# A change to a kernel

A Trainium2 kernel in Tile. Each change is traced through the code before it is run; then its result is given, and at the end why.

## The inputs

From the reference program:

~~~python
D_MODEL = 2048
BATCH = 1
SEQ = 512
DEPTH = 1
N_HEADS = 8
HEAD_DIM = 64
V_DIM = 2 * HEAD_DIM
ATTN_WIDTH = N_HEADS * V_DIM
Q_BLOCK = 128
CONV_CH = 1024
CONV_K = 31
D_FF = 5632
FFN_CONV_K = 3
PLE_DIM = 256
EPS = 1e-6
LN_EPS = 1e-5
Q_COLS = N_HEADS * 2 * HEAD_DIM
K_COLS = N_HEADS * 2 * HEAD_DIM
V_COLS = N_HEADS * V_DIM
GLU_COLS = 2 * CONV_CH
GATE_COLS = 2 * D_MODEL
IN_COLS = Q_COLS + K_COLS + V_COLS + GLU_COLS + GATE_COLS
kernel_name = "hybrid_diffattn_conformer_convffn_block"
_first_inputs = setup_inputs
~~~

The reference program's inputs, by name, type and shape:

~~~text
x: float32 [1, 512, 2048]
p: float32 [1, 1, 512, 256]
g_mix: float32 [1, 2048]
w_in: float32 [1, 2048, 9216]
lam_q1: float32 [1, 64]
lam_k1: float32 [1, 64]
lam_q2: float32 [1, 64]
lam_k2: float32 [1, 64]
g_subln: float32 [1, 128]
w_attn_br: float32 [1, 1024, 2048]
conv_w: float32 [1, 31, 1024]
conv_b: float32 [1, 1024]
ln_g: float32 [1, 1024]
ln_b: float32 [1, 1024]
w_conv_br: float32 [1, 1024, 2048]
w_o: float32 [1, 2048, 2048]
g_ffn: float32 [1, 2048]
w_up: float32 [1, 2048, 11264]
ffn_conv_w: float32 [1, 3, 11264]
ffn_conv_b: float32 [1, 11264]
w_down: float32 [1, 5632, 2048]
g_ple: float32 [1, 2048]
w_ple_gate: float32 [1, 2048, 2048]
w_ple_proj: float32 [1, 256, 2048]
g_final: float32 [2048]
~~~

## The kernel

This version passes the check below.

~~~python
from contextlib import ExitStack
import numpy as np
import concourse.bacc as bacc
import concourse.bass as bass
import concourse.tile as tile
from concourse import mybir
from concourse.bass_utils import run_bass_kernel_spmd
from concourse.masks import make_identity
F32 = mybir.dt.float32
F32R = mybir.dt.float32r
AF = mybir.ActivationFunctionType
ALU = mybir.AluOpType
AX = mybir.AxisListType
P = 128
S = 512
D = 2048
KD = D // P
NH = 8
CC = 1024
KC = CC // P
CK = 31
DFF = 5632
KF = DFF // P
PLE = 256
EPS = 1e-6
LN_EPS = 1e-5
LAM_INIT = 0.8 - 0.6
AHEAD = 16.0
OUTS = [[2 * g, 2 * g + 1, 2 * g + 8, 2 * g + 9] for g in range(4)]
PARTS = [12, 12, 12, 8]
H = S // 2
LEFT, RIGHT = slice(0, H), slice(H, S)
ORDER = [1, 5, 6, 2, 7, 3, 4]
CUTS = [5, 1, 2, 6, 7, 3, 4]
ALL, TOK_A, TOK_B = slice(0, S), slice(0, 256), slice(256, S)
CB = 6
KEPT = 4
WARM = 8
OUT = [2, 4, 4, 4, 2]
SLOTS = 75
RAWS = 7
C_GFFN, C_GPLE, C_GFIN = 0, 16, 32
C_CW = 48
C_CB = C_CW + KC * CK
C_LG = C_CB + KC
C_LB = C_LG + KC
C_FW = C_LB + KC
C_FB = C_FW + 2 * KF * 3
C_GS = C_FB + 2 * KF
C_LAM = C_GS + 1
NPAR = C_LAM + 256
class Group:
    def __init__(self, w, rhs, evict, tok=False, before=None, ns=ALL, keep=None):
        self.ns = ns
        self.w, self.rhs, self.evict, self.tok, self.before = w, rhs, evict, tok, before
        self.n = w.shape[0]
        self.nm = w.shape[3] // P
        self.keep = keep
class Pair:
    n = 7
    def __init__(self, w, rhs, evict, before=None, after=None):
        self.w, self.rhs, self.evict, self.before, self.after = w, rhs, evict, before, after
        self.kh = w.shape[2]
        self.raw, self.cut, self.ps, self.c = {}, {}, {}, {}
class Kernel:
    def __init__(self, tc, ctx, t):
        self.tc, self.nc, self.t = tc, tc.nc, t
        pool = lambda name, bufs, **k: ctx.enter_context(tc.tile_pool(name=name, bufs=bufs, **k))
        self.const = pool("const", 1)
        self.slots = pool("slots", SLOTS)
        self.wraw = pool("wraw", RAWS)
        self.whi = pool("whi", 4)
        self.wlo = pool("wlo", 4)
        self.small = pool("small", 4)
        self.mm = pool("mm", 5, space=bass.MemoryType.PSUM)
        self.aux = pool("aux", 3, space=bass.MemoryType.PSUM)
        self.dram = pool("dram", 1, space=bass.MemoryType.DRAM)
        self.bg = []
    def A(self, dt=F32):
        return self.slots.tile([P, S], dt, tag="a", name="a")
    def X(self):
        return self.aux.tile([P, S], F32, tag="x", name="x")
    def sm(self, n=4, tag="s"):
        return self.small.tile([P, n], F32, tag=tag + str(n), name="sm")
    def D(self, name):
        return self.dram.tile([P, S], F32, tag=name, name=name)
    def load(self, out, in_):
        self.tc.keep_in_program_order(self.nc.sync.dma_start(out=out, in_=in_))
    def add_bg(self, gen, rate=1):
        self.bg.append((gen, rate))
        return gen
    def pump(self):
        for item in list(self.bg):
            gen, rate = item
            for _ in range(rate):
                try:
                    next(gen)
                except StopIteration:
                    self.bg.remove(item)
                    break
    def drain(self, gen):
        for item in list(self.bg):
            if item[0] is gen:
                for _ in gen:
                    pass
                if item in self.bg:
                    self.bg.remove(item)
    def split(self, src, scale=None):
        nc = self.nc
        hi, lo = self.A(F32R), self.A(F32R)
        if scale is None:
            nc.scalar.activation(hi, src, AF.Copy)
            nc.vector.tensor_tensor(lo, src, hi.bitcast(F32), op=ALU.subtract)
        else:
            nc.scalar.activation(hi, src, AF.Copy, scale=scale)
            nc.vector.scalar_tensor_tensor(lo, src, scale, hi.bitcast(F32), op0=ALU.mult, op1=ALU.subtract)
        return hi, lo
    def operands(self, T, q, b1, b2):
        nc = self.nc
        def put(p, src, sign=1.0):
            t = T[p][q] = self.A(F32R)
            if sign == 1.0:
                nc.scalar.activation(t[:, LEFT], src, AF.Copy)
                nc.vector.tensor_tensor(t[:, RIGHT], src, t.bitcast(F32)[:, LEFT], op=ALU.subtract)
            else:
                nc.scalar.activation(t[:, LEFT], src, AF.Copy, scale=sign)
                nc.vector.scalar_tensor_tensor(t[:, RIGHT], src, sign, t.bitcast(F32)[:, LEFT], op0=ALU.mult, op1=ALU.subtract)
        u, v = self.A(), self.A()
        nc.vector.tensor_tensor(u[:, LEFT], b1[:, LEFT], b1[:, RIGHT], op=ALU.subtract)
        nc.vector.tensor_tensor(v[:, LEFT], u[:, LEFT], b2[:, RIGHT], op=ALU.add)
        nc.vector.tensor_tensor(u[:, RIGHT], b2[:, RIGHT], b1[:, RIGHT], op=ALU.subtract)
        nc.vector.tensor_tensor(v[:, RIGHT], v[:, LEFT], b2[:, LEFT], op=ALU.subtract)
        put(1, b1[:, LEFT])
        yield
        put(2, b2[:, LEFT])
        yield
        put(6, v[:, LEFT], -1.0)
        yield
        put(5, u[:, LEFT])
        yield
        put(7, u[:, RIGHT])
        yield
        put(3, b2[:, RIGHT])
        yield
        put(4, v[:, RIGHT])
        yield
    def ones_times(self, parts):
        ps = self.X()
        for n, x in enumerate(parts):
            ins = self.nc.tensor.matmul(ps, lhsT=self.onesr, rhs=x, start=n == 0, stop=n == 1)
            if n == 0:
                self.tc.keep_in_program_order(ins)
        return ps
    def colsum(self, acc):
        nc = self.nc
        parts = self.split(acc)
        yield from self.rest(2)
        ps, d, ss = self.ones_times(parts), self.A(), self.sm()
        for j in range(4):
            nc.vector.tensor_tensor(d[:, j * P:(j + 1) * P], ps[:, j * P:(j + 1) * P], self.ident, op=ALU.mult)
        nc.vector.tensor_reduce(ss, d.rearrange("p (a b) -> p a b", a=4), axis=AX.X, op=ALU.add)
        return ss
    def rest(self, n):
        for _ in range(n):
            yield
    def colsum_now(self, acc, js):
        nc = self.nc
        ps = self.X()
        for n, j in enumerate(js):
            nc.tensor.matmul(ps[:, n:n + 1], lhsT=acc[:, j * P:(j + 1) * P], rhs=self.ones[:, 0:1], start=True, stop=True)
        return ps[:, 0:len(js)]
    def rsqrt(self, ss, scale, eps, n=4):
        nc = self.nc
        v, r, a, r2 = (self.sm(n) for _ in range(4))
        nc.vector.tensor_scalar(v, ss, scale, eps, op0=ALU.mult, op1=ALU.add)
        nc.gpsimd.tensor_tensor(r, v, self.mhalf[:, :n], op=ALU.pow)
        nc.vector.scalar_tensor_tensor(a, v, -0.5, r, op0=ALU.mult, op1=ALU.mult)
        nc.vector.tensor_tensor(a, a, r, op=ALU.mult)
        nc.vector.scalar_tensor_tensor(r2, a, 1.5, r, op0=ALU.add, op1=ALU.mult)
        return r2
    def diag(self, r, n):
        nc = self.nc
        d = self.A()
        for j in range(n):
            nc.vector.tensor_scalar(d[:, j * P:(j + 1) * P], self.ident, r[:, j:j + 1], None, op0=ALU.mult)
        return d
    def bcast(self, r, n=4):
        parts = self.split(self.diag(r, 4))
        yield from self.rest(n)
        b = self.A()
        self.nc.scalar.activation(b, self.ones_times(parts), AF.Copy)
        return b
    def bcast_now(self, r, n):
        d, ps = self.diag(r, n), self.X()
        self.nc.tensor.matmul(ps[:, :n * P], lhsT=self.ones, rhs=d[:, :n * P], start=True, stop=True)
        return ps
    def square_add(self, src, acc):
        nc = self.nc
        if acc is None:
            acc = self.A()
            nc.scalar.activation(acc, src, AF.Square)
        else:
            q = self.A()
            nc.scalar.activation(q, src, AF.Square)
            nc.vector.tensor_tensor(acc, acc, q, op=ALU.add)
        return acc
    def run(self, groups):
        nc = self.nc
        chunks = [(g, c) for g in groups for c in range(g.n)]
        raws, preps, tiles = {}, {}, {}
        begun, new = set(), []
        work = [g.kh * 0.347 if isinstance(g, Pair) else 1.36 * g.nm for g, _ in chunks]
        def cut(hi, lo, w):
            nc.scalar.activation(hi, w, AF.Copy)
            nc.vector.tensor_tensor(lo, w, hi.bitcast(F32), op=ALU.subtract)
        def dma(i, kks=(slice(0, 2),)):
            if i < len(chunks):
                g, c = chunks[i]
                if isinstance(g, Pair):
                    h = {5: 2, 1: 0, 2: 1, 4: 3}.get(CUTS[c])
                    if h is not None:
                        g.raw[h] = self.wraw.tile([P, g.kh, P], F32, tag="w", name="wraw")
                        self.load(out=g.raw[h], in_=g.w[h])
                    return
                if i not in raws:
                    raws[i] = self.wraw.tile([P, 2, S], F32, tag="w", name="wraw")
                for kk in kks:
                    self.load(out=raws[i][:, kk, :g.nm * P], in_=g.w[c][:, kk])
        def loads(i):
            t, j = 0.0, i + 1
            while j < len(chunks) and t < AHEAD and j < i + 7:
                if j not in begun:
                    begun.add(j)
                    new.append(j)
                    dma(j)
                t += work[j]
                j += 1
        def add(g, to, h):
            nc.gpsimd.dma_start(out=g.raw[to], in_=g.w[h], accum_op=ALU.add)
        firsts = []
        def sums():
            while firsts:
                add(firsts.pop(), 2, 3)
            firsts.extend(chunks[j][0] for j in new if isinstance(chunks[j][0], Pair) and chunks[j][1] == 0)
            new.clear()
        def prep(i, kks=(slice(0, 2),)):
            if i >= len(chunks):
                return
            g, c = chunks[i]
            if isinstance(g, Pair):
                hi = self.whi.tile([P, g.kh, P], F32R, tag="w", name="whi")
                lo = self.wlo.tile([P, g.kh, P], F32R, tag="w", name="wlo")
                p = CUTS[c]
                while c == 0 and (firsts or new):
                    sums()
                cut(hi, lo, g.raw[{5: 2, 6: 2, 3: 2, 1: 0, 7: 0, 2: 1, 4: 3}[p]])
                g.cut[p] = hi, lo
                if p in (5, 1, 6):
                    add(g, *{5: (2, 0), 1: (0, 2), 6: (2, 1)}[p])
                return
            raw = raws[i]
            n = g.nm * P
            if g.keep is not None and c < KEPT:
                preps[i] = [self.A(F32R) for _ in range(2)], [self.A(F32R) for _ in range(2)]
                for hi, lo, w in zip(*preps[i], (raw[:, 0], raw[:, 1])):
                    cut(hi, lo, w)
                return
            if i not in preps:
                tiles[i] = (self.whi.tile([P, 2, S], F32R, tag="w", name="whi"),
                            self.wlo.tile([P, 2, S], F32R, tag="w", name="wlo"))
                preps[i] = [[x[:, kk] for kk in range(2)] for x in tiles[i]]
            hi, lo = tiles[i]
            for kk in kks:
                cut(hi[:, kk, :n], lo[:, kk, :n], raw[:, kk, :n])
        loadx = self.start(dma, prep)
        begun.update(range(3))
        cuts = 1
        for i, (g, c) in enumerate(chunks):
            for _ in range(2):
                next(loadx, None)
            sums()
            loads(i)
            while cuts < min(i + (3 if isinstance(g, Pair) else 2), len(chunks) - 1):
                cuts += 1
                prep(cuts)
            raws.pop(i, None)
            tiles.pop(i, None)
            if c == 0 and g.before:
                g.before()
            if isinstance(g, Pair):
                self.pair_step(g, c)
                self.pump()
                continue
            if c == 0:
                g.ps = [self.mm.tile([P, S], F32, tag="m", name="m") for _ in range(g.nm)]
            wh, wl = preps.pop(i)
            if g.keep is not None:
                g.keep.append((wh, wl))
            for kk in range(2):
                k = 2 * c + kk
                st, sp = k == 0, k == 2 * g.n - 1
                for m in range(g.nm):
                    self.products(g, m, k, wh[kk], wl[kk], st, sp)
            if c == g.n - 1:
                g.evict(g.ps)
            self.pump()
        g = self.again
        for m in range(g.nm):
            g.ps[m] = self.mm.tile([P, S], F32, tag="m", name="m")
            for k in range(2 * g.n):
                wh, wl = g.keep[k // 2]
                self.products(g, m, k, wh[k % 2], wl[k % 2], k == 0, k == 2 * g.n - 1)
                if k % 4 == 3:
                    self.pump()
            g.evict(m, g.ps[m])
    def pair_step(self, g, c):
        nc, p = self.nc, ORDER[c]
        name = {1: "b", 6: "b", 7: "b", 4: "b", 2: "a", 5: "c", 3: "c"}[p]
        new = name not in g.ps
        if new:
            g.ps[name] = self.mm.tile([P, S], F32, tag="m", name="m")
        ps = g.ps[name]
        hi, lo = g.cut.pop(p)
        for k in range(g.kh):
            t = g.rhs(p, k)
            nc.tensor.matmul(ps, lhsT=hi[:, k], rhs=t, start=new and k == 0, stop=False, skip_group_check=True)
            nc.tensor.matmul(ps[:, LEFT], lhsT=lo[:, k], rhs=t[:, LEFT], start=False, stop=k == g.kh - 1, skip_group_check=True)
        if p in (1, 6, 5, 4):
            x = g.c[p] = self.A()
            nc.scalar.activation(x, ps, AF.Copy)
        elif p == 2:
            nc.vector.tensor_tensor(g.c[1], ps, g.c[1], op=ALU.add)
        elif p == 7:
            nc.vector.tensor_tensor(g.c[5], ps, g.c[5], op=ALU.add)
        else:
            nc.vector.tensor_tensor(g.c[6], ps, g.c[6], op=ALU.add)
        if p == 4:
            g.evict(g.c[1], g.c[6], g.c[4], g.c[5])
        if g.after:
            g.after(c)
    def products(self, g, m, k, wh, wl, first, last):
        nc = self.nc
        xh, xl = g.rhs(k)
        ms = slice(m * P, (m + 1) * P)
        if g.tok:
            a = ((xh[:, ms], wh), (xh[:, ms], wl), (xl[:, ms], wh))
        else:
            a = ((wh[:, ms], xh[:, g.ns]), (wh[:, ms], xl[:, g.ns]), (wl[:, ms], xh[:, g.ns]))
        out = g.ps[m] if g.tok else g.ps[m][:, :g.ns.stop - g.ns.start]
        for n, (l, r) in enumerate(a):
            nc.tensor.matmul(out, lhsT=l, rhs=r, start=first and n == 0, stop=last and n == 2)
    def start(self, dma, prep):
        nc, t = self.nc, self.t
        gm = self.const.tile([P, KD], F32, name="gm")
        nc.scalar.dma_start(out=gm, in_=t["g_mix"])
        warm = self.const.tile([P, 1], F32, name="warm")
        nc.vector.memset(warm, 0.0)
        nc.scalar.activation(warm, warm, AF.Exp)
        z, ps = self.A(F32R), self.X()
        nc.vector.memset(z.bitcast(F32), 0.0)
        for _ in range(WARM):
            nc.tensor.matmul(ps, lhsT=z[:, :P], rhs=z, start=True, stop=True)
        self.xs, xr = [], []
        def load(k):
            xr.append(self.A())
            self.load(out=xr[k], in_=t["xT"][:, k, :])
            self.xs.append(self.split(xr[k], gm[:, k:k + 1]))
        def rest():
            for k in range(4, KD):
                load(k)
                yield
        for kk in range(2):
            load(kk)
            dma(0, [kk])
            prep(0, [kk])
        for k in range(2, 4):
            load(k)
        for i in range(1, 3):
            dma(i)
            if i < 2:
                prep(i)
        self.ident = self.const.tile([P, P], F32, name="ident")
        make_identity(nc, self.ident)
        self.ones = self.const.tile([P, P], F32, name="ones")
        nc.gpsimd.memset(self.ones, 1.0)
        self.onesr = self.const.tile([P, P], F32R, name="onesr")
        nc.vector.tensor_copy(self.onesr, self.ones)
        self.mhalf = self.const.tile([P, 4], F32, name="mhalf")
        nc.gpsimd.memset(self.mhalf, -0.5)
        self.par = self.const.tile([P, NPAR], F32, name="par")
        def stats():
            acc = None
            for k in range(KD):
                while len(xr) <= k:
                    yield
                if k == 8:
                    self.constants()
                acc = self.square_add(xr[k], acc)
                xr[k] = None
                if k < 6 or k % 2:
                    yield
            ss = yield from self.colsum(acc)
            self.r1 = self.rsqrt(ss, 1.0 / D, EPS)
            self.rb1 = yield from self.bcast(self.r1)
        self.g_stats = self.add_bg(stats())
        return rest()
    def constants(self):
        nc, t = self.nc, self.t
        self.load(out=self.par, in_=t["par"])
        self.dist = self.const.tile([P, S], F32, name="dist")
        nc.gpsimd.iota(self.dist, pattern=[[-1, S]], base=384, channel_multiplier=1, allow_small_or_imprecise_dtypes=True)
        nc.gpsimd.affine_select(out=self.dist, in_=self.dist, pattern=[[-1, S]], compare_op=ALU.is_ge, fill=1e37, base=384, channel_multiplier=1)
        lp, ls = self.const.tile([P, 128], F32, name="lamp"), self.sm(2)
        for c in range(2):
            o = C_LAM + 128 * c
            nc.vector.tensor_tensor(lp[:, 64 * c:64 * c + 64], self.par[:, o:o + 64], self.par[:, o + 64:o + 128], op=ALU.mult)
        nc.vector.tensor_reduce(ls, lp.rearrange("p (a b) -> p a b", a=2), axis=AX.X, op=ALU.add)
        le = self.sm(2)
        nc.scalar.activation(le, ls, AF.Exp)
        self.nlam = self.const.tile([P, 1], F32, name="nlam")
        nc.vector.tensor_tensor(self.nlam, le[:, 1:2], le[:, 0:1], op=ALU.subtract)
        nc.vector.tensor_scalar(self.nlam, self.nlam, -LAM_INIT, None, op0=ALU.add)
        self.gsub = self.const.tile([P, 1], F32, name="gsub")
        nc.vector.tensor_scalar(self.gsub, self.col(C_GS), 1.0 - LAM_INIT, None, op0=ALU.mult)
    def col(self, c):
        return self.par[:, c:c + 1]
    def attention(self):
        nc = self.nc
        units = [(h, i) for h in range(NH) for i in range(4)]
        live = {}
        def scores(h, i):
            q, (kh, kl) = self.q[h], self.k[h]
            w = (i + 1) * P
            if i == 0:
                bias = self.A()
                nc.scalar.activation(bias, self.dist, AF.Copy, scale=-8.0 * 2.0 ** -(h + 1))
                live[h] = bias, self.sm(4, "ss"), self.A()
            bias = live[h][0]
            nm, sums, rc = self.sm(2, "nm"), self.sm(2, "su"), self.sm(2, "rc")
            es = []
            for c in range(2):
                s = self.X()
                n = max(w, 256)
                nc.tensor.matmul(s[:, :n], lhsT=q[c][:, i * P:(i + 1) * P], rhs=kh[c][:, :n], start=True, stop=False)
                nc.tensor.matmul(s[:, :n], lhsT=q[c][:, i * P:(i + 1) * P], rhs=kl[c][:, :n], start=False, stop=True)
                e = self.A()
                nc.vector.tensor_tensor_reduce(out=e[:, :w], in0=s[:, :w], in1=bias[:, 384 - i * P:S], scale=-0.125, scalar=3.0e38,
                                               op0=ALU.add, op1=ALU.min, accum_out=nm[:, c:c + 1])
                nc.scalar.activation(e[:, :w], e[:, :w], AF.Exp, scale=-1.0, bias=nm[:, c:c + 1], accum_out=sums[:, c:c + 1])
                es.append(e)
            nc.vector.reciprocal(rc, sums)
            nc.vector.tensor_tensor(rc[:, 1:2], rc[:, 1:2], self.nlam, op=ALU.mult)
            nc.vector.tensor_scalar(es[0][:, :w], es[0][:, :w], rc[:, 0:1], None, op0=ALU.mult)
            nc.vector.scalar_tensor_tensor(es[0][:, :w], es[1][:, :w], rc[:, 1:2], es[0][:, :w], op0=ALU.mult, op1=ALU.add)
            live[h, i] = es[0]
        def transposes(h, i):
            a = live.pop((h, i))
            w = (i + 1) * P
            ps, at = self.X(), self.A()
            for b in range(i + 1):
                nc.tensor.transpose(out=ps[:, b * P:(b + 1) * P], in_=a[:, b * P:(b + 1) * P], identity=self.ident)
            nc.scalar.activation(at[:, :w], ps[:, :w], AF.Copy)
            live[h, i] = at
        def values(h, i):
            at = live.pop((h, i))
            ps = self.X()
            hv = slice((h % 4) * P, (h % 4 + 1) * P)
            for b in range(i + 1):
                nc.tensor.matmul(ps[:, :P], lhsT=at[:, b * P:(b + 1) * P], rhs=self.v[h // 4][b][:, hv], start=b == 0, stop=b == i)
            _, ss, o = live[h]
            oi = o[:, i * P:(i + 1) * P]
            nc.scalar.activation(oi, ps[:, :P], AF.Copy)
            sq = self.small.tile([P, P], F32, tag="sq", name="sq")
            nc.scalar.activation(sq, oi, AF.Square, accum_out=ss[:, i:i + 1])
        def finish(h):
            _, ss, o = live.pop(h)
            r = self.rsqrt(ss, 1.0 / P, EPS)
            for i in range(4):
                oi = o[:, i * P:(i + 1) * P]
                nc.vector.tensor_scalar(oi, oi, r[:, i:i + 1], None, op0=ALU.mult)
            yield
            ps, of = self.X(), self.A()
            for i in range(4):
                nc.tensor.transpose(out=ps[:, i * P:(i + 1) * P], in_=o[:, i * P:(i + 1) * P], identity=self.ident)
            nc.scalar.activation(of, ps, AF.Copy, scale=self.gsub)
            self.os[h] = self.split(of)
        fin = []
        n = step = 0
        pend = []
        while n < len(units) or pend or fin:
            for f in list(fin):
                try:
                    next(f)
                except StopIteration:
                    fin.remove(f)
            for p in list(pend):
                age = step - p[0]
                if age == 2:
                    transposes(*p[1])
                if age == 4:
                    values(*p[1])
                    pend.remove(p)
                    if p[1][1] == 3:
                        fin.append(finish(p[1][0]))
            if n < len(units) and units[n][0] in self.q:
                scores(*units[n])
                pend.append((step, units[n]))
                n += 1
            step += 1
            yield
    def conv(self):
        nc = self.nc
        ys = []
        for ct in range(KC):
            while ct not in self.us:
                yield
            u, y = self.us.pop(ct), self.A()
            w = C_CW + ct * CK
            nc.scalar.activation(y, u, AF.Identity, scale=self.col(w + CK - 1), bias=self.col(C_CB + ct))
            for k in range(CK - 2, -1, -1):
                s = CK - 1 - k
                nc.vector.scalar_tensor_tensor(y[:, s:], u[:, :S - s], self.col(w + k), y[:, s:], op0=ALU.mult, op1=ALU.add)
                yield
            ys.append(y)
        acc = self.A()
        nc.vector.tensor_tensor(acc, ys[0], ys[1], op=ALU.add)
        for y in ys[2:]:
            nc.vector.tensor_tensor(acc, acc, y, op=ALU.add)
            yield
        ss = yield from self.colsum(acc)
        mu = self.sm()
        nc.vector.tensor_scalar(mu, ss, 1.0 / CC, None, op0=ALU.mult)
        mb = yield from self.bcast(mu, CB)
        yield
        acc = None
        for y in ys:
            nc.vector.tensor_tensor(y, y, mb, op=ALU.subtract)
            acc = self.square_add(y, acc)
            yield
            yield
        ss = yield from self.colsum(acc)
        rb = yield from self.bcast(self.rsqrt(ss, 1.0 / CC, LN_EPS), CB)
        yield
        for ct, y in enumerate(ys):
            nc.vector.scalar_tensor_tensor(y, y, self.col(C_LG + ct), rb, op0=ALU.mult, op1=ALU.mult)
            sg = self.A()
            nc.scalar.activation(sg, y, AF.Sigmoid, bias=self.col(C_LB + ct))
            nc.vector.scalar_tensor_tensor(y, y, self.col(C_LB + ct), sg, op0=ALU.add, op1=ALU.mult)
            yield
            yield
            self.cs[ct] = self.split(y)
            yield
            yield
    def build(self):
        nc, t = self.nc, self.t
        wi = t["w_in"]
        groups = []
        self.q, self.k, self.v = {}, {}, {}
        self.os, self.us, self.cs = {}, {}, {}
        rhs_x = lambda k: self.xs[k]
        def ev_v(half):
            def f(ps):
                vs = [self.A() for _ in ps]
                if half == 0:
                    for v, p in zip(vs, ps):
                        nc.scalar.activation(v, p, AF.Copy)
                else:
                    scale_v(vs, ps)
                self.v[half] = vs
            return f
        def scale_v(vs, src):
            for tb in range(4):
                nc.vector.tensor_scalar(vs[tb], src[tb], self.r1[:, tb:tb + 1], None, op0=ALU.mult)
        def scaled(ps, rb):
            a = self.A()
            nc.vector.tensor_tensor(a, ps, rb, op=ALU.mult)
            return a
        def ev_qk(h0):
            def f(ps):
                if h0 == 0:
                    self.drain(self.g_stats)
                    scale_v(self.v[0], self.v[0])
                z = [scaled(p, self.rb1) for p in ps]
                self.add_bg(heads(h0, z))
            return f
        def heads(h0, z):
            top, bot = slice(0, 64), slice(64, P)
            parts = []
            for j in range(2):
                q, k = z[j], z[2 + j]
                sq, kh, kl = ([self.A(F32R) for _ in range(2)] for _ in range(3))
                ql = self.A(F32R)
                for c, r in enumerate((top, bot)):
                    nc.scalar.activation(sq[c][r], q[r], AF.Copy)
                    nc.vector.tensor_tensor(ql[r], q[r], sq[c].bitcast(F32)[r], op=ALU.subtract)
                    nc.scalar.activation(kh[c][r], k[r], AF.Copy)
                    nc.vector.tensor_tensor(kl[c][r], k[r], kh[c].bitcast(F32)[r], op=ALU.subtract)
                parts.append((sq, kh, kl, ql))
                yield
            yield
            for sq, kh, kl, ql in parts:
                for c, (r, o) in enumerate(((top, bot), (bot, top))):
                    for dst, src in ((sq[c], ql), (kh[c], kh[c]), (kl[c], kl[c])):
                        self.load(out=dst.bitcast(F32)[o], in_=src.bitcast(F32)[r])
            yield
            yield
            for j, (sq, kh, kl, ql) in enumerate(parts):
                self.k[h0 + j] = kh, kl
                self.q[h0 + j] = sq
        order = [("v", 0), ("qk", 0), ("qk", 2), ("v", 1), ("qk", 4), ("qk", 6)]
        for gi, (kind, a) in enumerate(order):
            if kind == "v":
                groups.append(Group(wi[gi], rhs_x, ev_v(a), tok=True))
            else:
                groups.append(Group(wi[gi], rhs_x, ev_qk(a)))
        def ev_glu(i):
            def f(ps):
                z = [scaled(p, self.rb1) for p in (ps[2], ps[3], ps[0], ps[1])]
                for j in range(2):
                    nc.scalar.activation(z[j], z[j], AF.Sigmoid)
                    nc.vector.tensor_tensor(z[2 + j], z[2 + j], z[j], op=ALU.mult)
                    self.us[2 * i + j] = z[2 + j]
            return f
        for i in range(4):
            groups.append(Group(wi[6 + i], rhs_x, ev_glu(i)))
        ga, gc = {}, {}
        def ev_gate(dst, mg):
            def f(ps):
                for m in range(4):
                    z = scaled(ps[m], self.rb1)
                    nc.scalar.activation(z, z, AF.Sigmoid)
                    dst[4 * mg + m] = z
            return f
        def ev_attn(mg):
            def f(ps):
                for m in range(4):
                    z = ga[4 * mg + m]
                    nc.vector.tensor_tensor(z, ps[m], z, op=ALU.mult)
            return f
        ms = {}
        def ev_conv(mg):
            def chain(zs):
                for m, z in zs:
                    nc.vector.tensor_tensor(z, z, ga.pop(m), op=ALU.add)
                    ms[m] = self.split(z)
                    yield
            def f(ps):
                zs = []
                for m in range(4):
                    z = gc.pop(4 * mg + m)
                    nc.vector.tensor_tensor(z, ps[m], z, op=ALU.mult)
                    zs.append((4 * mg + m, z))
                self.chain(chain(zs))
            return f
        self.chains = []
        for mg in range(4):
            groups.append(Group(wi[10 + mg], rhs_x, ev_gate(ga, mg)))
        for mg in range(4):
            groups.append(Group(t["w_attn"][mg], lambda k: self.os[k], ev_attn(mg),
                                before=(lambda: self.drain(self.g_attn)) if mg == 0 else None))
        for mg in range(4):
            groups.append(Group(wi[14 + mg], rhs_x, ev_gate(gc, mg)))
        def before_conv():
            self.drain(self.g_conv)
            self.xs = None
        for mg in range(4):
            groups.append(Group(t["w_conv"][mg], lambda k: self.cs[k], ev_conv(mg), before=before_conv if mg == 0 else None))
        x1d, T2 = {}, {p: {} for p in ORDER}
        self.x1 = {}
        xr = {}
        later = []
        def load_res(mg):
            def f():
                if mg == 0:
                    self.finish_chains()
                for m in OUTS[mg]:
                    xr[m] = self.A()
                    self.load(out=xr[m], in_=t["xT"][:, m, :])
                if mg == 3:
                    load_p()
            return f
        def ev_res(mg):
            def chain():
                h = {}
                for m in OUTS[mg]:
                    self.nacc = self.square_add(xr[m], self.nacc)
                    h[m] = self.A()
                    nc.scalar.activation(h[m], xr[m], AF.Copy, scale=self.col(C_GFFN + m))
                    x1d[m] = self.D(f"x1d{m}")
                    self.load(out=x1d[m], in_=xr[m])
                    yield
                for q in OUTS[mg][:2]:
                    ops = self.operands(T2, q, h[q], h[q + 8])
                    if mg < 2:
                        yield from ops
                    else:
                        later.append(ops)
            def f(ps):
                for m, p in zip(OUTS[mg], ps):
                    nc.vector.tensor_tensor(xr[m], p, xr[m], op=ALU.add)
                self.chain(chain())
            return f
        def scales():
            yield from stats("rb2")()
            self.nrb2 = self.A()
            nc.scalar.activation(self.nrb2, self.rb2, AF.Copy, scale=-1.0)
        self.nacc = None
        def stats(name):
            def f():
                ss = yield from self.colsum(self.nacc)
                self.nacc = None
                b = yield from self.bcast(self.rsqrt(ss, 1.0 / D, EPS))
                setattr(self, name, b)
            return f
        for mg in range(4):
            groups.append(Group(t["w_o"][mg], lambda k: ms[k], ev_res(mg), before=load_res(mg)))
        ps_, pjd = [], {}
        def load_p():
            for k in range(2):
                a = self.A()
                self.load(out=a, in_=t["pT"][:, k, :])
                ps_.append(self.split(a))
        def ev_proj(mg):
            def f(ps):
                if mg == 0:
                    self.finish_chains()
                    self.chain(scales())
                for m in range(4):
                    z = self.A()
                    if m % 2:
                        nc.scalar.activation(z, ps[m], AF.Copy)
                    else:
                        nc.vector.tensor_copy(z, ps[m])
                    pjd[4 * mg + m] = self.D(f"pjd{4 * mg + m}")
                    self.load(out=pjd[4 * mg + m], in_=z)
                for ops in later:
                    next(ops, None)
                    next(ops, None)
            return f
        for mg in range(4):
            groups.append(Group(t["w_proj"][mg], lambda k: ps_[k], ev_proj(mg)))
        hid = {}
        def fold(c, eng):
            eng.tensor_tensor(c[:, LEFT], c[:, LEFT], c[:, RIGHT], op=ALU.add)
        def first_up():
            for ops in later:
                for _ in ops:
                    pass
        def ev_up(j):
            def chain(c11, c12, c21, c22):
                ys = []
                for l, r, rb, ch in ((c11, c12, self.rb2, j), (c21, c22, self.nrb2, KF + j)):
                    u, y = self.A(), self.A()
                    nc.vector.tensor_tensor(u[:, LEFT], l[:, LEFT], l[:, RIGHT], op=ALU.add)
                    nc.vector.tensor_tensor(u[:, RIGHT], r[:, LEFT], r[:, RIGHT], op=ALU.add)
                    nc.vector.tensor_tensor(u, u, rb, op=ALU.mult)
                    yield
                    w = C_FW + 3 * ch
                    nc.scalar.activation(y, u, AF.Identity, scale=self.col(w + 2), bias=self.col(C_FB + ch))
                    for s in (1, 2):
                        nc.vector.scalar_tensor_tensor(y[:, s:], u[:, :S - s], self.col(w + 2 - s), y[:, s:], op0=ALU.mult, op1=ALU.add)
                    ys.append(y)
                    yield
                yg, yv = ys
                nc.scalar.activation(yg, yg, AF.Silu)
                nc.vector.tensor_tensor(yg, yg, yv, op=ALU.mult)
                hid[j] = self.D(f"hid{j}")
                self.load(out=hid[j], in_=yg)
                yield
            def f(*c):
                self.finish_chains()
                self.chain(chain(*c))
            return f
        F0 = [sum(PARTS[:i]) for i in range(len(PARTS))]
        hs = {}
        def fetch(pi):
            raw = {}
            for f in range(F0[pi], F0[pi] + PARTS[pi] + 2):
                if f < F0[pi] + PARTS[pi]:
                    raw[f] = self.A()
                    self.load(out=raw[f], in_=hid[f])
                if f - 2 >= F0[pi]:
                    hs[f - 2] = self.split(raw.pop(f - 2))
                yield
        for j in range(KF):
            groups.append(Pair(t["w_up"][j], lambda p, k: T2[p][k], ev_up(j), before=first_up if j == 0 else None))
        builders = {}
        def ready(pi, mg):
            def f():
                if mg == 0:
                    if pi == 0:
                        self.finish_chains()
                        builders[0] = fetch(0)
                    for _ in builders[pi]:
                        pass
                if pi == 0:
                    for m in range(4 * mg, 4 * mg + 4):
                        self.x1[m] = self.A()
                        self.load(out=self.x1[m], in_=x1d[m])
                if mg == 1 and pi + 1 < len(PARTS):
                    builders[pi + 1] = self.add_bg(fetch(pi + 1))
            return f
        def ev_down(mg):
            def f(ps):
                for m in range(4):
                    z = self.x1[4 * mg + m]
                    nc.vector.tensor_tensor(z, ps[m], z, op=ALU.add)
            return f
        for pi, n in enumerate(PARTS):
            for mg in range(4):
                groups.append(Group(t["w_down"][mg][F0[pi] // 2:(F0[pi] + n) // 2], lambda k, pi=pi: hs[F0[pi] + k],
                                    ev_down(mg), before=ready(pi, mg)))
        h2, pj = {}, {}
        def split_x1():
            for k in range(KD):
                h2[k] = self.split(self.x1[k], self.col(C_GPLE + k))
                self.nacc = self.square_add(self.x1[k], self.nacc)
                if k % 2:
                    yield
            yield from stats("rb3")()
        def begin_gate():
            self.g_split = self.add_bg(split_x1())
            next(self.g_split)
            next(self.g_split)
        def load_pj(mg):
            def f():
                if mg == 0:
                    begin_gate()
                for m in range(4 * mg, 4 * mg + 4):
                    pj[m] = self.A()
                    self.load(out=pj[m], in_=pjd[m])
            return f
        def ev_gate2(m0, ns=ALL):
            def chain(zs):
                for m, z in zs:
                    z = z[:, ns]
                    x = self.x1[m][:, ns]
                    nc.scalar.activation(z, z, AF.Sigmoid)
                    nc.vector.tensor_tensor(z, z, pj[m][:, ns], op=ALU.mult)
                    nc.vector.tensor_tensor(z, z, x, op=ALU.add)
                    if m == 0:
                        self.nacc = self.A()
                        nc.scalar.activation(self.nacc, z, AF.Square)
                    else:
                        q = self.A()[:, ns]
                        nc.scalar.activation(q, z, AF.Square)
                        nc.vector.tensor_tensor(self.nacc[:, ns], self.nacc[:, ns], q, op=ALU.add)
                    nc.scalar.activation(x, z, AF.Copy, scale=self.col(C_GFIN + m))
                    yield
                if m == KD - 1:
                    yield from final(ns)
            def f(ps):
                if m0 == 0:
                    self.drain(self.g_split)
                zs = []
                for m, p in enumerate(ps):
                    z = self.A()
                    nc.vector.tensor_tensor(z[:, ns], p[:, :ns.stop - ns.start], self.rb3[:, ns], op=ALU.mult)
                    zs.append((m0 + m, z))
                self.chain(chain(zs))
            return f
        def final(ns):
            js = range(ns.start // P, ns.stop // P)
            n = ns.stop - ns.start
            r = self.rsqrt(self.colsum_now(self.nacc, js), 1.0 / D, EPS, len(js))
            rb = self.bcast_now(r, len(js))
            yield
            m = 0
            for w in OUT:
                o = self.wraw.tile([P, 4, 256], F32, tag="w", name="o")
                for x in range(w):
                    nc.vector.tensor_tensor(o[:, x], rb[:, :n], self.x1[m + x][:, ns], op=ALU.mult)
                nc.sync.dma_start(out=t["out"][m:m + w, :, ns].rearrange("m p n -> p m n"), in_=o[:, :w])
                m += w
                yield
        kept = []
        for mg in range(4):
            groups.append(Group(t["w_gate"][mg], lambda k: h2[k], ev_gate2(4 * mg, TOK_A if mg == 3 else ALL),
                                ns=TOK_A if mg == 3 else ALL, keep=kept if mg == 3 else None, before=load_pj(mg)))
        self.again = Group(t["w_gate"][3], lambda k: h2[k], lambda m, ps: ev_gate2(12 + m, TOK_B)([ps]), ns=TOK_B, keep=kept)
        self.again.ps = {}
        self.g_attn = self.add_bg(self.attention())
        self.g_conv = self.add_bg(self.conv(), 3)
        self.run(groups)
        self.finish_chains()
    def chain(self, gen):
        self.chains.append(self.add_bg(gen, 2))
    def finish_chains(self):
        for c in self.chains:
            self.drain(c)
        self.chains = []
def _chunks(w):
    k, m = w.shape
    return np.ascontiguousarray(w.reshape(k // 256, 2, P, m // S, S).transpose(3, 0, 2, 1, 4))
def _cols(v):
    return v.reshape(-1, v.shape[-1] // P, P).transpose(2, 1, 0).reshape(P, -1)
def kernel(x, p, g_mix, w_in, lam_q1, lam_k1, lam_q2, lam_k2, g_subln, w_attn_br, conv_w, conv_b, ln_g, ln_b, w_conv_br,
           w_o, g_ffn, w_up, ffn_conv_w, ffn_conv_b, w_down, g_ple, w_ple_gate, w_ple_proj, g_final):
    wi = w_in[0]
    q, k, v, glu, gates = wi[:, :1024], wi[:, 1024:2048], wi[:, 2048:3072], wi[:, 3072:5120], wi[:, 5120:]
    cols = []
    for kind, a in (("v", 0), ("qk", 0), ("qk", 2), ("v", 512), ("qk", 4), ("qk", 6)):
        if kind == "v":
            cols.append(v[:, a:a + 512])
        else:
            cols += [q[:, a * P:(a + 2) * P], k[:, a * P:(a + 2) * P]]
    for i in range(4):
        cols += [glu[:, 256 * i:256 * i + 256], glu[:, 1024 + 256 * i:1024 + 256 * i + 256]]
    cols.append(gates)
    o_cols = np.concatenate([np.arange(P * m, P * m + P) for g in OUTS for m in g])
    up = w_up[0].reshape(2, KD // 2, P, 2, KF, P).transpose(4, 3, 0, 2, 1, 5).reshape(KF, 4, P, KD // 2, P)
    lam = np.concatenate([lam_q1[0], lam_k1[0], lam_q2[0], lam_k2[0]])
    par = np.concatenate([_cols(g_ffn[0]), _cols(g_ple[0]), _cols(g_final), _cols(conv_w[0]), _cols(conv_b[0]),
                          _cols(ln_g[0]), _cols(ln_b[0]), _cols(ffn_conv_w[0]), _cols(ffn_conv_b[0]), _cols(g_subln[0]),
                          np.broadcast_to(lam, (P, 256))], axis=1)
    arrays = {
        "xT": x[0].T.reshape(KD, P, S).transpose(1, 0, 2),
        "pT": p[0, 0].T.reshape(PLE // P, P, S).transpose(1, 0, 2),
        "g_mix": _cols(g_mix[0]),
        "par": par,
        "w_in": _chunks(np.concatenate(cols, axis=1)),
        "w_attn": _chunks(w_attn_br[0]),
        "w_conv": _chunks(w_conv_br[0]),
        "w_o": _chunks(w_o[0][:, o_cols]),
        "w_up": up,
        "w_down": _chunks(w_down[0]),
        "w_gate": _chunks(w_ple_gate[0]),
        "w_proj": _chunks(w_ple_proj[0]),
    }
    arrays = {n: np.ascontiguousarray(a) for n, a in arrays.items()}
    nc = bacc.Bacc("TRN2", target_bir_lowering=False, num_devices=1, dynamic_dma_scratch_size=2048)
    t = {n: nc.dram_tensor(n, a.shape, F32, kind="ExternalInput").ap() for n, a in arrays.items()}
    t["out"] = nc.dram_tensor("out", (KD, P, S), F32, kind="ExternalOutput").ap()
    with tile.TileContext(nc) as tc, ExitStack() as ctx:
        Kernel(tc, ctx, t).build()
    r = run_bass_kernel_spmd(nc, [arrays], core_ids=[0])
    o = r.results[0]["out"]
    return np.ascontiguousarray(o.reshape(D, S).T).reshape(1, S, D)
~~~

## The check

Each version is built for the chip and then run in the instruction-level simulator with its race detector on. The run must end, and the outputs must be finite and agree with the reference within bounds. A version can fail by a data race, a semaphore race, a deadlock, NaN or inf, wrong values, a read of memory that it has not written, or a refusal by the build. The simulator fills memory that was never written with NaN and refuses most reads of bytes that still belong to an earlier tile. Tile gives a tile its slot at its first write; tiles of one tag take their slots in the order in which the code first writes them, while other ready work may be reordered; a deadlock over slots is found when the kernel is built. The race detector takes semaphore waits and drains, with what follows from them, as order. Queue order serves between TensorE's matmuls and transposes, except in the row-tile case below; on another engine it does not order a compute instruction's write after an earlier compute instruction's read, whatever the distance. It also counts as data races, when nothing orders them, two engines on one PSUM bank and 32-partition quadrant, reads included; two matmuls from different row tiles of one tiling mode into one bank and quadrant; and two Pool instructions in which different Q7 cores both read or both write the same 16 partitions, the cores being counted from each operand's start partition. A wait on an engine's compute instruction covers its earlier compute instructions. Most reads of SBUF or PSUM bytes last written under another tensor's name are refused, padding included.

## Change 1, to the kernel above

~~~diff
--- before.py
+++ after.py
@@ -37,7 +37,7 @@
 KEPT = 4
 WARM = 8
 OUT = [2, 4, 4, 4, 2]
-SLOTS = 75
+SLOTS = 72
 RAWS = 7
 C_GFFN, C_GPLE, C_GFIN = 0, 16, 32
 C_CW = 48
~~~

### Trace

1. One hunk: `SLOTS = 75` becomes `SLOTS = 72`. It sets the buffer count of `self.slots`, one tag "a", tiles `[P, S]` of 2 KiB per partition. Every `self.A()` draws on it. No instruction, PSUM bank, shape or index changes, and SBUF use falls by 6 KiB.

2. Question: does any point in code order need more than 72 live "a" tiles? A tile holds its slot from its first write to its last access. If demand exceeds 72, the question becomes whether later work can run ahead and free a slot.

3. Input projections, around pump 49. Live: `xs` 32, `rb1` 1, `v[1]` 4, `os` for heads 0 to 3 8, head 5 6, heads 6 and 7 with `ql` 14. Attention adds `o` of head 4, two `at`, one `e` of (4,3), the bias of head 5 and two new `e`, which is 7. The total is 72, so this place just fits.

4. End of the first gate groups. Live: `xs` 32, `rb1` 1, `os` 16, `ga` 16, conv 8 plus the current `u`. That is 74, over 72. The conv taps on the current `u` write a `y` already placed, so they can run and free `u`; 73 remain. The attention-branch matmuls need no new "a" tile, and their evictions are in place on `z = ga[4 * mg + m]`. With one of five `mm` buffers held by the waiting eviction, four remain, enough for a group. Matmuls of its last group then release `os[0]`. Reordering can resolve this place.

5. `w_o`, `load_res(3)`. Live: `ms` 32, `T2` 28, four `xr`/`h` of group 2, `nacc` 1, `xr` 4, then `ps_` splits with one raw tile, 5. That is 74. Chunk 0 of this group only reads `ms[0]`, `ms[1]` and weights loaded earlier; it can run first and free four slots. This closes the same way.

6. Up phase: `T2` 56, `rb2` and `nrb2` 2, plus about ten `c`, `u`, `y` tiles, near 68. Down phase: `x1` 16, two parts of `hs` 48, a few raw tiles, near 67. Both fit.

7. Last gate group, mg = 3. `split_x1` leaves `h2` at 16 splits, 32 tiles. `x1` is 16, `rb3` 1, `nacc` 1. `load_pj(3)` adds `pj` 4. `if g.keep is not None and c < KEPT` gives two hi and two lo tiles for each of 4 chunks, 16. Sum: 70. The chain of group 2 has ended, since two steps per pump finish four tiles in about two pumps, so its `z` and `pj` are gone.

8. The eviction then runs `z = self.A()` for `m` 0 to 3 before the chain starts: 71, 72, 73, 74. The chain's `q = self.A()[:, ns]` is the 75th. The old constant equals this peak exactly. With 72, `z[0]` and `z[1]` are written and `z[2]` waits.

9. Can anything run ahead and free a slot?
 - `h2` and the kept weights are also read by `self.again`, whose outer loop is over `m`; each `m` reads all of `k`, so their last read is at m = 3.
 - `pj[12..15]` and `x1` are needed by the TOK_B chains and `final`; `rb3` by the TOK_B evictions; `nacc` is still accumulated.
 - `z[0]` is read by the Square into `q`, whose first write comes after `z[2]` and `z[3]` in tag order, so `z[0]` cannot be released.

10. Could m = 3 of `again` run first? `self.mm` has 5 buffers. `ps[2]` and `ps[3]` of the group remain unevicted, because their evictions write `z[2]` and `z[3]`. Three buffers are free, for m = 0, 1, 2. Their evictions write new `z` tiles behind `z[2]`. The PSUM tile for m = 3 therefore gets no buffer, and its matmuls never read `h2`. The Trainium skill allows only VectorE or ScalarE to read PSUM out, and here that read is the blocked instruction. The circle is closed: `z[2]` needs a slot, every slot's last reader stands behind `z[2]` or behind a PSUM buffer that `z[2]`'s group holds.

11. Weighing: steps 4 and 5 exceed 72 but have work that frees slots. Step 8 exceeds it with none, on every schedule. No value or race fault arises, since no instruction changed. The forecast is a slot deadlock, found at the build.

Verdict before the run: it deadlocks (chance of passing: 4 in 100).

### Result

The version deadlocked.

~~~text
DeadlockException: Deadlock detected!
Tile a_21945 (needed by I-21946, InstTensorTensor from kernel.py::858) is waiting for a slot of tag 'a' (without tag= or offset=, a tile's tag is its name) of pool 'slots' (bufs=72); all of that tag's slots are held by a_17690, a_17692, a_17694, a_17696, a_17886, a_17888, a_17890, a_17892, a_18110, a_18112, a_18114, a_18116, a_18342, a_18344, a_18346, a_18348, a_20682, a_20683, a_20688, a_20689, a_20695, a_20696, a_20702, a_20703, a_20745, a_20746, a_20752, a_20753, a_20789, a_20790, a_20796, a_20797, a_20833, a_20834, a_20840, a_20841, a_20877, a_20878, a_20884, a_20885, a_20921, a_20922, a_2 [cut]
Tile m_22187 (needed by I-22188, InstMatmult from kernel.py::351) is waiting for a slot of tag 'm' (without tag= or offset=, a tile's tag is its name) of pool 'mm' (bufs=5); all of that tag's slots are held by m_21701, m_21702, m_21963, m_22071, m_22129.
If the tiles on a line above must be live at the same time, raise bufs= for their tag or give some of them another tag.
  line 934, in kernel: with tile.TileContext(nc) as tc, ExitStack() as ctx:
~~~

## Trying a fix

Steps 8 to 10 found it. `a_21945` is `z[2]`; `m_21701` and `m_21702` are its group's unevicted PSUM tiles; `m_22187` is `again`'s m = 3. Against 72, 75 are wanted: 70 long-lived, four `z`, one `q`. The repair tried here saves three in `ev_gate2`.

~~~diff
--- before.py
+++ after.py
@@ -834,17 +834,15 @@
             def chain(zs):
                 for m, z in zs:
-                    z = z[:, ns]
                     x = self.x1[m][:, ns]
                     nc.scalar.activation(z, z, AF.Sigmoid)
                     nc.vector.tensor_tensor(z, z, pj[m][:, ns], op=ALU.mult)
-                    nc.vector.tensor_tensor(z, z, x, op=ALU.add)
+                    nc.vector.tensor_tensor(x, z, x, op=ALU.add)
                     if m == 0:
                         self.nacc = self.A()
-                        nc.scalar.activation(self.nacc, z, AF.Square)
+                        nc.scalar.activation(self.nacc, x, AF.Square)
                     else:
-                        q = self.A()[:, ns]
-                        nc.scalar.activation(q, z, AF.Square)
-                        nc.vector.tensor_tensor(self.nacc[:, ns], self.nacc[:, ns], q, op=ALU.add)
-                    nc.scalar.activation(x, z, AF.Copy, scale=self.col(C_GFIN + m))
+                        nc.scalar.activation(z, x, AF.Square)
+                        nc.vector.tensor_tensor(self.nacc[:, ns], self.nacc[:, ns], z, op=ALU.add)
+                    nc.scalar.activation(x, x, AF.Copy, scale=self.col(C_GFIN + m))
                     yield
                 if m == KD - 1:
@@ -854,8 +852,11 @@
                     self.drain(self.g_split)
                 zs = []
+                n = ns.stop - ns.start
                 for m, p in enumerate(ps):
-                    z = self.A()
-                    nc.vector.tensor_tensor(z[:, ns], p[:, :ns.stop - ns.start], self.rb3[:, ns], op=ALU.mult)
-                    zs.append((m0 + m, z))
+                    o = m * n % S
+                    if o == 0:
+                        z = self.A()
+                    nc.vector.tensor_tensor(z[:, o:o + n], p[:, :n], self.rb3[:, ns], op=ALU.mult)
+                    zs.append((m0 + m, z[:, o:o + n]))
                 self.chain(chain(zs))
             return f
~~~

Four half-width `z` share two tiles, and the square reuses `z` once the sum is in `x1`, so `q` is gone: 70 + 2 = 72, an exact fit. The `z` pairs are released before `final` takes its `diag` tile and before the TOK_B eviction. In-place updates keep the arithmetic, and Tile orders the overlaps. The message shows that every earlier peak had been scheduled. The remaining risk is a miscount, with no slot to spare. Chance of passing: 90 in 100.

The patched version passed the check.

The run confirms that 72 slots suffice once `ev_gate2` needs two tiles for `z` and none for `q`; the patched version was not run on a chip. The two savings were not tested apart. The patch cures the fault and keeps the cut, but a shared `z` tile is freed only after both its halves. Scaling in place in PSUM might be another place to mend, at the price of longer-held `mm` buffers; it was not tried.

## Why change 1 failed

The deciding rule is in the build's message: a new tile waits until a holder of its tag's slot is released, and raising the count is only one way out. Before the change, `SLOTS = 75` protected these lines, since it covered the 70 long-lived tiles, the four of `z` and the one of `q` without any tile having to be released early.

On a chip. The build stops while the instructions are being ordered, so no program exists and nothing reaches a chip.

The trace in hindsight. The forecast was right, by the right cause. Steps 7 to 10 decided it and hold: the sum of 70 recounts, and the patched version, which needs two further tiles there, passes with 72. Steps 4 and 5 argued that work running ahead frees slots where 74 tiles are wanted; the pass shows that those places can be scheduled with 72, as the patch leaves them alone, but it does not check their counts.

To carry over. When a pool's buffer count is cut, add up the live tiles of the tag at each wide point. Where the sum exceeds the new count, check whether any holder's last reader can run before the waiting write, counting the PSUM buffers that reader needs too. If none can, look there for half-used tiles and for temporaries that can reuse a dead one.
